# A change to a kernel

A Trainium2 kernel in Tile. Each change is traced through the code before it is run; then its result is given, and at the end why.

## The inputs

From the reference program:

~~~python
D_MODEL = 1024
BATCH = 1
SEQ = 256
DEPTH = 2
HEAD_DIM = 64
Q_BLOCK = 128
GLA_HEADS = 4
GLA_DK = 64
GLA_DV = 128
GLA_GATE_RANK = 16
GLA_GATE_TAU = 16.0
GLA_CHUNK = 64
DSA_HEADS = 8
IDX_HEADS = 8
IDX_DIM = 64
DSA_TOPK_MAX = 256
FOX_HEADS = 8
FORGET_BIAS_MEAN = 2.0
DIL_HEADS = 8
DIL_PATTERNS = ((128, 1), (512, 4), (2048, 16))
REL_BUCKETS = 32
REL_MAX_DIST = 2048
REL_HEADS = 8
D_FF = 2816
N_EXPERTS = 8
TOP_K = 2
D_FF_EXPERT = 3584
ALPHA = (2 * DEPTH) ** 0.25
BETA = (8 * DEPTH) ** -0.25
LN_EPS = 1e-5
AB_SPLITS = (GLA_HEADS * GLA_DK, GLA_HEADS * GLA_DK, GLA_HEADS * GLA_DV, GLA_HEADS * GLA_DV, GLA_GATE_RANK,
             DSA_HEADS * HEAD_DIM, DSA_HEADS * HEAD_DIM, DSA_HEADS * HEAD_DIM,
             IDX_HEADS * IDX_DIM, IDX_DIM, IDX_HEADS)
CD_SPLITS = (FOX_HEADS * HEAD_DIM, FOX_HEADS * HEAD_DIM, FOX_HEADS * HEAD_DIM, FOX_HEADS,
             DIL_HEADS * HEAD_DIM, DIL_HEADS * HEAD_DIM, DIL_HEADS * HEAD_DIM)
W_AB = sum(AB_SPLITS)
def setup_inputs(seed=0):
    out = dict(first_inputs(seed))
    for name, value in second_inputs(seed + 1).items():
        if name != "x":
            out[name + "_2"] = value
    return out
def setup_inputs(seed=0):
    import zlib
    import numpy as np
    out = dict(_drawn_inputs(seed))
    spreads = {}
    factors = {'b_gate_a': 4.054,
     'g_norm_a': 8.0,
     'b_forget': 33.664,
     'mix_norm_g_2': 5.167,
     'conv_b_2': 9.813,
     'conv_ln_g_2': 18.81,
     'conv_ln_b_2': 19.562,
     'ffn_norm_g_2': 3.972,
     'final_norm_g_2': 7.738}
    for name, (base, spread) in spreads.items():
        noise = np.random.default_rng([zlib.crc32(name.encode()), seed]).standard_normal(out[name].shape)
        drawn = base * np.exp(spread * noise) if base else spread * noise
        out[name] = jnp.asarray(drawn.astype(out[name].dtype))
    for name, factor in factors.items():
        out[name] = (out[name] * factor).astype(out[name].dtype)
    return out
~~~

## The kernel

This version passes the check below. Parts that the changes do not touch are left out, as marked.

~~~python
import math
from contextlib import ExitStack
import numpy as np
import concourse.bass as bass
import concourse.tile as tile
from concourse import mybir
from concourse._compat import with_exitstack
F32 = mybir.dt.float32
F32R = mybir.dt.float32r
BF16 = mybir.dt.bfloat16
I32 = mybir.dt.int32
U32 = mybir.dt.uint32
AF = mybir.ActivationFunctionType
ALU = mybir.AluOpType
AX = mybir.AxisListType
P = 128
D = 1024
T = 256
NEG = -1e30
ALPHA = 4.0 ** 0.25
FF = 2816
FFE = 3584
NE = 8
R_RAW = 3
N_SPLIT = 3
AHEAD = 2
NATIVE2 = ()
class Stream:
    def __init__(self, tc, raw_pool, pool, blocks, n_raw=R_RAW, n_split=N_SPLIT, ahead=AHEAD, native=()):
        self.tc, self.nc = tc, tc.nc
        self.raw_slots = [(raw_pool, "wraw")] * n_raw
        self.split_slots = [pool] * n_split
        self.blocks, self.native = blocks, native
        self.base_ahead = ahead
        self.ready, self.raws = [], []
        self.n_raw = self.n_used = 0
        self.more_raw = self.more_split = ([], 0)
        self.first = False
    def more(self, blocks, *pools):
        self.more_raw = ([(p, t) for p, t, n in pools for _ in range(n)], self.n_used + blocks)
    def wider(self, blocks, pool, n):
        self.more_split = ([pool] * n, self.n_used + blocks)
    @staticmethod
    def _slot(base, more, i):
        slots = base + more[0] if i < more[1] else base
        return slots[i % len(slots)]
    def _load(self):
        pool, tag = self._slot(self.raw_slots, self.more_raw, self.n_raw)
        raw = pool.tile([P, 2048], F32, tag=tag, name="wraw")
        for c in self._parts(self.n_raw):
            self.nc.sync.dma_start(raw[:, c], self.blocks[self.n_raw][:, c])
        self.n_raw += 1
        self.raws.append(raw)
    def _parts(self, i):
        return [slice(0, 2048)] if i else [slice(0, 1024), slice(1024, 2048)]
    def _split(self):
        nc = self.nc
        i = self.n_used + len(self.ready)
        raw = self.raws.pop(0)
        if i in self.native:
            self.ready.append((raw, None))
            return
        pool = self._slot(self.split_slots, self.more_split, i)
        wh = pool.tile([P, 2048], F32R, tag="wh", name="wh")
        wl = pool.tile([P, 2048], F32R, tag="wl", name="wl")
        for c in self._parts(i):
            nc.scalar.activation(wh[:, c], raw[:, c], AF.Copy)
            nc.vector.tensor_tensor(wl[:, c], raw[:, c], wh[:, c].bitcast(F32), op=ALU.subtract)
        self.ready.append((wh, wl))
    def take(self):
        if self.first:
            with self.tc.high_priority():
                self._fill()
        else:
            self._fill()
        self.n_used += 1
        return self.ready.pop(0)
    def _fill(self):
        n = len(self.blocks)
        deep = len(self.raw_slots)
        if self.n_used < self.more_raw[1]:
            deep = max(deep, min(deep + len(self.more_raw[0]), self.more_raw[1] - self.n_used))
        while self.n_raw < min(self.n_used + deep, n):
            self._load()
        ahead = self.base_ahead
        if self.n_used < self.more_split[1]:
            ahead += len(self.more_split[0])
        while self.n_used + len(self.ready) < min(self.n_used + 1 + ahead, self.n_raw):
            self._split()
@with_exitstack
def tile_model(ctx, tc, io, out, upto=None):
    nc = tc.nc
    cp = ctx.enter_context(tc.tile_pool(name="cp", bufs=1))
    xp = ctx.enter_context(tc.tile_pool(name="xp", bufs=6))
    rawp = ctx.enter_context(tc.tile_pool(name="rawp", bufs=R_RAW))
    wp = ctx.enter_context(tc.tile_pool(name="wp", bufs=N_SPLIT))
    sp = ctx.enter_context(tc.tile_pool(name="sp", bufs=4))
    ps = ctx.enter_context(tc.tile_pool(name="ps", bufs=1, space=bass.MemoryType.PSUM))
    def ffn_order(w1, w3, w2, n, lag=1):
        r = []
        for j in range(n):
            r += [w1[j], w3[j]]
            if j >= lag:
                r.append(w2[j - lag])
        return r + [w2[j] for j in range(n - lag, n)]
    NF, NM = FF // 256, FFE // 256
# ... lines 107 to 111 left out
    order += moe_order
    second = len(order)
    order += [io["w_in2"][i] for i in range(10)] + [io["w_out2"][i] for i in range(4)]
    order += ffn_order(io["w1_2"], io["w3_2"], io["w2_2"], NF)
    ws = Stream(tc, rawp, wp, order, native=[second + i for i in NATIVE2])
    groups = {"acc": (0, 1, 2, 3), "mm": (4, 5, 6, 7), "lg4": (0, 1, 2, 3), "lg": (2, 3), "ppt": (4, 5), "po": (6,),
              "pj": (7,), "acc0": (0, 1), "acc1": (2, 3)}
    turns = {g: 0 for g in groups}
    def bank(group, name):
        i = groups[group][turns[group] % len(groups[group])]
        turns[group] += 1
        return ps.tile([P, 512], F32, tag="bank%d" % i, name=name)
    def mmt(name="mm"):
        return bank("mm", name)
    def mm(o, l, r, start, stop):
        nc.tensor.matmul(o, l, r, start=start, stop=stop, skip_group_check=True)
    def mm3(o, lh, ll, rh, rl, start, stop):
        mm(o, lh, rh, start, False)
        mm(o, lh, rl, False, False)
        mm(o, ll, rh, False, stop)
    def split_to(oh, ol, src):
        nc.scalar.activation(oh, src, AF.Copy)
        nc.vector.tensor_tensor(ol, src, oh.bitcast(F32), op=ALU.subtract)
    def tok(tt):
        return slice(tt * P, (tt + 1) * P)
    def half(nh):
        return slice(nh * 512, (nh + 1) * 512)
    def load_const(pool, name):
        ap = io[name]
        t = pool.tile(list(ap.shape), F32, tag=name, name=name, bufs=1)
        nc.gpsimd.dma_start(t, ap)
        return t
    def bcast(pool, ap, name):
        t = pool.tile([P, D], F32, tag=name, name=name, bufs=1)
        nc.gpsimd.dma_start(t, ap.partition_broadcast(P))
        return t
    def ln_params(pool, gi):
        return bcast(pool, io["ln_g"][gi], "lng"), bcast(pool, io["ln_b"][gi], "lnb")
    def transpose_tile(src, tt, oh, ol, full=None, group="mm"):
        for kk in range(2):
            pt = bank(group, "ptr")
            for j in range(4):
                k = kk * 4 + j
                nc.tensor.transpose(pt[:, tok(j)], src[:, tok(k)], ident)
            v = pt.rearrange("p (j t) -> p j t", j=4)
            ks = slice(kk * 4, kk * 4 + 4)
            split_to(oh[:, ks, tok(tt)], ol[:, ks, tok(tt)], v)
            if full is not None:
                nc.scalar.activation(full[:, ks, tok(tt)], v, AF.Copy)
    def new_xT():
        h = xp.tile([P, 8, T], F32R, tag="b8", name="xTh")
        l = xp.tile([P, 8, T], F32R, tag="b8", name="xTl")
        return h, l
    def new_oT():
        h = xp.tile([P, 8, T], F32R, tag="b8", name="oTh")
        l = xp.tile([P, 8, T], F32R, tag="b8", name="oTl")
        return h, l
    def take8():
        return [w if w is None else w.rearrange("p (k n) -> p k n", k=8) for w in ws.take()]
    def take2():
        return [w.rearrange("p (k n) -> p k n", k=2) for w in ws.take()]
    def proj_cols(xT, full=None, group="mm"):
        wh, wl = take8()
        o = bank(group, "pc")
        for ct in range(2):
            for k in range(8):
                oc = o[:, ct * 256:(ct + 1) * 256]
                if wl is None:
                    mm(oc, wh[:, k, tok(ct)], full[:, k, :], k == 0, k == 7)
                else:
                    mm3(oc, wh[:, k, tok(ct)], wl[:, k, tok(ct)], xT[0][:, k, :], xT[1][:, k, :], k == 0, k == 7)
        return o.rearrange("p (c t) -> p c t", c=2)
    def proj_tok(xT, n=1, group="mm"):
        w_ = [take8() for _ in range(n)]
        o_ = [bank(group, "pt") for _ in range(n)]
        for tt in range(2):
            for (wh, wl), o in zip(w_, o_):
                for k in range(8):
                    mm3(o[:, tt * 256:(tt + 1) * 256], xT[0][:, k, tok(tt)], xT[1][:, k, tok(tt)],
                        wh[:, k, :], wl[:, k, :], k == 0, k == 7)
        o_ = [o.rearrange("p (c t) -> p c t", c=2) for o in o_]
        return o_ if n > 1 else o_[0]
    def proj_small(xT, w, name):
        o = mmt("psm")
        for k in range(8):
            for i, (a, b) in enumerate(((0, 0), (0, 1), (1, 1), (1, 0))):
                mm(o[:8, :T], w[a][:, k, :], xT[b][:, k, :], k == 0 and i == 0, k == 7 and i == 3)
        s_ = sp.tile([8, T], F32, tag="psm", name="psm", bufs=1)
        nc.vector.tensor_copy(s_, o[:8, :T])
        r = mmt(name)[:, :16].rearrange("p (t h) -> p t h", t=2)
        for tt in range(2):
            nc.tensor.transpose(r[:, tt, :], s_[:, tok(tt)], ident[:8, :8])
        return r
    def out_mms(acc, oT, w, k0, tt, first, last):
        for kk in range(2):
            for nh in range(2):
                mm3(acc[nh], oT[0][:, k0 + kk, tok(tt)], oT[1][:, k0 + kk, tok(tt)],
                    w[0][:, kk, half(nh)], w[1][:, kk, half(nh)], first and kk == 0, last and kk == 1)
    def new_acc(t):
        return [bank("acc%d" % t, "acc%d" % nh) for nh in range(2)]
    def rstd_of(var, eps, scale=1.0, n=1):
        v = sp.tile([P, n], F32, tag="rs_a%d" % n, name="rs_a")
        nc.gpsimd.tensor_scalar(v, var, scale, eps, op0=ALU.mult, op1=ALU.add)
        r = sp.tile([P, n], F32, tag="rs_b%d" % n, name="rs_b")
        nc.gpsimd.tensor_tensor(r, v, mhalf[:, :n], op=ALU.pow)
        return r
    def residual_ln(pool, x, acc, params, xn, tt, xT):
        with tc.high_priority():
            _residual_ln(pool, x, acc, params, xn, tt, xT)
    def _residual_ln(pool, x, acc, params, xn, tt, xT):
        g, b = params
        r = pool.tile([P, D], F32, tag="r", name="r", bufs=2)
        s2 = sp.tile([P, 2], F32, tag="s2", name="s2")
# ... lines 225 to 227 left out
        nmu = sp.tile([P, 1], F32, tag="nmu", name="nmu")
        nc.vector.scalar_tensor_tensor(nmu, s2[:, 0:1], s2[:, 1:2], mrow, op0=ALU.add, op1=ALU.mult)
        ss = sp.tile([P, 1], F32, tag="ss", name="ss")
        nc.scalar.activation(xn[:, tt], r, AF.Square, bias=nmu, scale=1.0, accum_out=ss)
        rs = rstd_of(ss, 1e-5, 1.0 / D)
        for nh in range(2):
            c = half(nh)
            nc.vector.scalar_tensor_tensor(r[:, c], r[:, c], nmu, g[:, c], op0=ALU.add, op1=ALU.mult)
            nc.vector.scalar_tensor_tensor(xn[:, tt, c], r[:, c], rs, b[:, c], op0=ALU.mult, op1=ALU.add)
        transpose_tile(xn[:, tt], tt, *xT, group="acc%d" % tt)
    def rms_tile(pool, h, g, o):
        ss = sp.tile([P, 1], F32, tag="ss", name="ss")
        nc.scalar.activation(o, h, AF.Square, accum_out=ss)
        rs = rstd_of(ss, 1e-6, 1.0 / D)
        nc.vector.scalar_tensor_tensor(o, h, rs, g, op0=ALU.mult, op1=ALU.mult)
    def ffn(fp, fr, fw, xT, n, finish):
        accs = [new_acc(0), new_acc(1)]
        ws.more(3 * n, (fr, "wraw", 4))
        ws.wider(3 * n, fw, 1)
        ws.first = False
        def silu(h1):
            s1 = fp.tile([P, 2, 256], F32, tag="s1", name="s1")
            nc.scalar.activation(s1, h1, AF.Silu)
            return s1
        def gate(s1, h3):
            a = fp.tile([P, 2, 256], F32, tag="a", name="a")
            nc.vector.tensor_tensor(a, s1, h3, op=ALU.mult)
            return a
        def turn(a):
            pt = mmt("pa")
            for ft in range(2):
                for tt in range(2):
                    nc.tensor.transpose(pt[:, tok(ft * 2 + tt)], a[:, tt, tok(ft)], ident)
            ah = fp.tile([P, 2, T], F32R, tag="ah", name="ah")
            al = fp.tile([P, 2, T], F32R, tag="al", name="al")
            split_to(ah, al, pt.rearrange("p (f t) -> p f t", f=2))
            return ah, al
        h1, h3 = proj_tok(xT, 2)
        a = gate(silu(h1), h3)
        for j in range(1, n):
            s1 = silu(proj_tok(xT))
            aT = turn(a)
            a = gate(s1, proj_tok(xT))
            w = take2()
            if j < n - 1:
                for tt in range(2):
                    out_mms(accs[tt], aT, w, 0, tt, j == 1, False)
        w1 = take2()
        out_mms(accs[0], aT, w, 0, 0, False, False)
        aT1 = turn(a)
        out_mms(accs[0], aT1, w1, 0, 0, False, True)
        finish(0, accs[0])
        out_mms(accs[1], aT, w, 0, 1, False, False)
        out_mms(accs[1], aT1, w1, 0, 1, False, True)
        finish(1, accs[1])
    def make_rows(mk, oh, table, which):
        pb = mmt("pb")
        mm(pb[:8, :384], tabs[:, table, :], oh, True, True)
        sb = mk([8, 384], "sb")
        nc.vector.tensor_copy(sb, pb[:8, :384])
        scr = tc.dram_tile([8, 384], F32, name="scr%d" % which)
        nc.gpsimd.dma_start(scr, sb)
        rows = tc.dram_tile([P, 3072], F32, name="rows%d" % which)
        nc.gpsimd.dma_start(rows, scr.rearrange("h m -> (h m)").partition_broadcast(P))
        return rows
    def load_strip(pool, rows):
        st = pool.tile([P, 8, 256], F32, tag="strip", name="strip")
        src = bass.AP(tensor=rows.tensor, offset=rows.offset + 127, ap=[[3071, P], [384, 8], [1, 256]])
        nc.gpsimd.dma_start(st, src)
        return st
    def attention(mk, mkT, qT, kT, v, strip, extra, oT, k0, lg="lg", on_act=False):
        zs = {}
        def scores(tt, q):
            S = P * (tt + 1)
            lgs = [bank(lg, "lg").rearrange("p (i s) -> p i s", i=2) for _ in range(2)]
            for i in range(2):
                hp = 2 * q + i
                for j in range(2):
                    r = slice(j * 64, j * 64 + 64)
                    mm(lgs[j][:, i, :S], qT[r, hp, tok(tt)], kT[r, hp, :S], True, extra is None)
                if extra:
                    for j in range(2):
                        l, r = extra(hp * 2 + j, tt)
                        mm(lgs[j][:, i, :S], l, r, False, True)
            zs[tt, q] = []
            for j in range(2):
                z = mk([P, 2, 256], "z")
                mx = sp.tile([P, 2], F32, tag="mx", name="mx")
                nm = sp.tile([P, 2], F32, tag="nm", name="nm")
                sm = sp.tile([P, 2], F32, tag="sm", name="sm")
                rs = sp.tile([P, 2], F32, tag="rsm", name="rsm")
                for i in range(2):
                    h = (2 * q + i) * 2 + j
                    nc.vector.tensor_tensor_reduce(z[:, i, :S], lgs[j][:, i, :S], strip(h)[:, 256 - S:], 1.0, -3e38,
                                                   op0=ALU.add, op1=ALU.max, accum_out=mx[:, i:i + 1])
                nc.vector.tensor_scalar(nm, mx, -1.0, None, op0=ALU.mult)
                for i in range(2):
                    nc.scalar.activation(z[:, i, :S], z[:, i, :S], AF.Exp, bias=nm[:, i:i + 1], scale=1.0,
                                         accum_out=sm[:, i:i + 1])
                nc.vector.reciprocal(rs, sm)
                for i in range(2):
                    if on_act:
                        nc.scalar.activation(z[:, i, :S], z[:, i, :S], AF.Copy, scale=rs[:, i:i + 1])
                    else:
                        nc.vector.tensor_scalar(z[:, i, :S], z[:, i, :S], rs[:, i:i + 1], None, op0=ALU.mult)
                zs[tt, q].append(z)
        def values(tt, q):
            pTs = []
            for z in zs.pop((tt, q)):
                pt = bank("ppt", "ppt")
                for i in range(2):
                    for st in range(tt + 1):
                        nc.tensor.transpose(pt[:, tok(i * (tt + 1) + st)], z[:, i, tok(st)], ident)
                pT = mkT([P, 4 * P], "pT")
                n = 2 * (tt + 1) * P
                nc.scalar.activation(pT[:, :n], pt[:, :n], AF.Copy)
                pTs.append(pT)
            po = bank("po", "po")[:, :T].rearrange("p (i t) -> p i t", i=2)
            for i in range(2):
                for st in range(tt + 1):
                    for j in range(2):
                        h = (2 * q + i) * 2 + j
                        mm(po[j * 64:(j + 1) * 64, i, :], v[:, st, h * 64:(h + 1) * 64],
                           pTs[j][:, tok(i * (tt + 1) + st)], st == 0, st == tt)
            c = slice(k0 + 2 * q, k0 + 2 * q + 2)
            split_to(oT[0][:, c, tok(tt)], oT[1][:, c, tok(tt)], po)
        return scores, values
    STEPS = ((0, 0), (0, 1), (1, 0), (1, 1))
    class Mix:
        def __init__(self, oT, finish):
            self.oT, self.finish = oT, finish
            self.w, self.acc = [], [None, None]
        def part(self, tt, i):
            if i == 0:
                self.acc[tt] = new_acc(tt)
            if i == len(self.w):
                self.w.append(take2())
            out_mms(self.acc[tt], self.oT, self.w[i], 2 * i, tt, i == 0, i == 3)
            if i == 3:
                self.finish(tt, self.acc[tt])
    def neg_log_sigmoid(mk, o, xin, shape):
        ab, e, u, c = [mk(shape, "ls" + n) for n in ("ab", "e", "u", "c")]
        eng = nc.vector
        nc.scalar.activation(ab, xin, AF.Abs)
        nc.scalar.activation(c, xin, AF.Copy)
        nc.scalar.activation(e, ab, AF.Exp, scale=-1.0)
        eng.tensor_tensor(ab, ab, c, op=ALU.subtract)
        eng.tensor_scalar(u, e, 1.0, None, op0=ALU.add)
        eng.tensor_scalar(c, u, -1.0, None, op0=ALU.add)
        eng.tensor_tensor(e, e, c, op=ALU.subtract)
        nc.scalar.activation(u, u, AF.Ln)
        nc.scalar.activation(c, u, AF.Exp, scale=-1.0)
# ... lines 380 to 383 left out
    def stop(name, t):
        if upto == name:
            for tt in range(2):
                nc.sync.dma_start(out[tok(tt), :], t[:, tt, :])
            return True
        return False
    x = xp.tile([P, 2, D], F32, tag="b8", name="x0")
    ident = cp.tile([P, P], F32, tag="ident", name="ident")
    with tc.high_priority():
        nc.sync.dma_start(x[:, 0], io["x"][0:P, :])
        nc.sync.dma_start(ident, io["c_ident"])
        nc.sync.dma_start(x[:, 1], io["x"][P:2 * P, :])
    mhalf = cp.tile([P, 4], F32, tag="mhalf", name="mhalf")
    nc.gpsimd.memset(mhalf, -0.5)
    mrow = cp.tile([P, 1], F32, tag="mrow", name="mrow")
    nc.gpsimd.memset(mrow, -1.0 / D)
    xT = new_xT()
    for tt in range(2):
# ... lines 402 to 405 left out
    nident = cp.tile([P, P], BF16, tag="nident", name="nident")
    nc.vector.tensor_scalar(nident, ident, NEG, None, op0=ALU.mult)
    with tc.tile_pool(name="l0", bufs=1) as lp:
        def t2(shape, name):
            return lp.tile(shape, F32, tag="t2", name=name, bufs=4)
        oT = new_oT()
        sel = lp.tile([P, 2, 256], BF16, tag="sel", name="sel")
        qT = lp.tile([P, 4, T], F32, tag="qT", name="qT")
        kT = lp.tile([P, 4, T], F32, tag="kT", name="kT")
        vb = lp.tile([P, 2, 512], F32, tag="vb", name="vb")
        with tc.tile_pool(name="gla", bufs=1) as gp:
            def g2(shape, name):
                return gp.tile(shape, F32, tag="g2", name=name, bufs=4)
# ... lines 419 to 421 left out
            gnorm = gp.tile([P, P], F32, tag="gnorm", name="gnorm")
# ... lines 423 to 427 left out
            kiT = gp.tile([P, T], F32, tag="kiT", name="kiT")
            nc.scalar.activation(kiT, misc[:, 0, :], AF.Copy)
            gw = gp.tile([P, T], F32, tag="gw", name="gw")
# ... lines 431 to 433 left out
            qiT = gp.tile([P, 4, T], F32, tag="qiT", name="qiT")
# ... lines 435 to 437 left out
            wi = gp.tile([P, 2, 8], F32, tag="wi", name="wi")
# ... lines 439 to 444 left out
            for tt in range(2):
                S = P * (tt + 1)
                sc = gp.tile([P, 256], F32, tag="sc", name="sc", bufs=2)
# ... lines 448 to 463 left out
                for r in range(8):
                    m8 = sp.tile([P, 8], F32, tag="m8", name="m8")
# ... lines 466 to 478 left out
            va = gp.tile([P, 2, 512], F32, tag="va", name="va")
            for i in range(2):
                nc.scalar.activation(va[:, :, i * 256:(i + 1) * 256], proj_tok(xT), AF.Copy)
            sg = gp.tile([P, 2, 512], F32, tag="sg", name="sg")
# ... lines 483 to 487 left out
            for tt in range(2):
                QK = gp.tile([P, 2, 7, P], F32, tag="QK", name="QK")
                QX = gp.tile([P, 2, P], F32, tag="QX", name="QX", bufs=2)
                E2 = gp.tile([P, 2, 8, P], F32, tag="E2", name="E2")
                for pr in range(2):
                    gt = g[:, tt, tok(pr)]
                    for hf in range(2):
                        pe = mmt("pe")
                        if hf == 0:
                            mm(pe, gt, cE[:, 0:4, :], True, True)
                        else:
                            mm(pe[:, :384], gt, cE[:, 4:7, :], True, True)
                            mm(pe[:, 384:], gt, cE[:, 7 + tt, :], True, True)
                        nc.scalar.activation(E2[:, pr, hf * 4:(hf + 1) * 4, :], pe.rearrange("p (l t) -> p l t", l=4), AF.Exp)
                for lv in range(7):
# ... lines 503 to 506 left out
                    nc.vector.tensor_tensor(ov[:, :, :, 1, :], ev[:, :, :, 1, :], qv[:, :, :, 1, :], op=ALU.mult)
                nc.vector.tensor_tensor(QX, E2[:, :, 7, :], (kaT if tt == 0 else qaT)[:, :, tok(tt)], op=ALU.mult)
                xl.append(QX)
                at = t2([P, 4, P], "AT")
                nc.gpsimd.memset(at, 0.0)
                for lp2 in range(4):
                    pas = [bank("acc", "pA").rearrange("p (l a t) -> p l a t", l=2, a=2) for _ in range(2)]
                    for l in range(2):
                        lv = lp2 * 2 + l
                        for pr in range(2):
                            for j in range(2):
                                r = slice(j * 64, j * 64 + 64)
                                if lv < 7:
                                    mm(pas[j][:, l, pr, :], QK[r, pr, lv, :], QK[r, pr, lv, :], True, True)
                                else:
                                    mm(pas[j][:, l, pr, :], kaT[r, pr, tok(tt)], qaT[r, pr, tok(tt)], True, True)
                    for j in range(2):
# ... lines 524 to 528 left out
            for i in range(2):
                nc.scalar.activation(qT[:, 2 * i:2 * i + 2, :], proj_cols(xT), AF.Copy, scale=0.125)
            cross = g2([P, 4, P], "cross")
            pxs = [mmt("pX")[:, :T].rearrange("p (a t) -> p a t", a=2) for _ in range(2)]
# ... lines 533 to 538 left out
            for tt in range(2):
# ... lines 540 to 545 left out
                ss = sp.tile([P, 4], F32, tag="ssg", name="ssg")
                o_s = g2([P, 4, P], "o_s")
                sq = g2([P, P], "sq")
                nc.scalar.activation(o_s, po.rearrange("p (h v) -> p h v", h=4), AF.Copy)
                for h in range(4):
                    nc.scalar.activation(sq, o_s[:, h, :], AF.Square, accum_out=ss[:, h:h + 1])
                rs = rstd_of(ss, 1e-5, 1.0 / P, n=4)
                for h in range(4):
                    nc.vector.scalar_tensor_tensor(o_s[:, h, :], o_s[:, h, :], rs[:, h:h + 1], sg[:, tt, tok(h)],
                                                   op0=ALU.mult, op1=ALU.mult)
                pt = mmt("pgt")
                for h in range(4):
                    nc.tensor.transpose(pt[:, tok(h)], o_s[:, h, :], ident)
                split_to(oT[0][:, 0:4, tok(tt)], oT[1][:, 0:4, tok(tt)], pt.rearrange("p (h t) -> p h t", h=4))
            for i in range(2):
                nc.scalar.activation(kT[:, 2 * i:2 * i + 2, :], proj_cols(xT), AF.Copy)
        with tc.tile_pool(name="t0", bufs=1) as tp, tc.tile_pool(name="t0w", bufs=2) as wo:
            lnp = ln_params(tp, 0)
            oh = tp.tile([33, 2, 384], F32, tag="oh", name="oh")
            nc.gpsimd.dma_start(oh, io["c_oh"][:, 1:3, :])
            ws.wider(6, wo, 2)
            xn = xp.tile([P, 2, D], F32, tag="b8", name="xn")
            xT2 = new_xT()
            scores, values = attention(t2, lambda sh, n: tp.tile(sh, F32, tag="r", name=n, bufs=2), qT, kT, vb,
                                       lambda h: strip[:, h, :], lambda h, tt: (nident, sel[:, tt, :P * (tt + 1)]), oT, 4)
            mix = Mix(oT, lambda tt, acc: residual_ln(tp, x, acc, lnp, xn, tt, xT2))
            for i in range(2):
                scores(0, i)
                nc.scalar.activation(vb[:, :, i * 256:(i + 1) * 256], proj_tok(xT, group="pj"), AF.Copy)
            values(0, 0)
            mix.part(0, 0)
# ... lines 577 to 579 left out
            scores(1, 1)
            ws.first = False
            mix.part(0, 2)
            values(1, 0)
# ... lines 584 to 588 left out
            x = xn
            rows += [make_rows(t2, oh[:, i, :], i, i + 1) for i in range(2)]
    if stop("l0mix", x):
        return
    with tc.tile_pool(name="f0", bufs=2) as fp, tc.tile_pool(name="f0r", bufs=4) as fr, tc.tile_pool(name="f0w", bufs=1) as fw:
        lnp = ln_params(fp, 1)
        xn = xp.tile([P, 2, D], F32, tag="b8", name="xn")
# ... lines 596 to 600 left out
    with tc.tile_pool(name="l1", bufs=1) as lp:
        def t2(shape, name):
            return lp.tile(shape, F32, tag="t2", name=name, bufs=6)
        strip = load_strip(lp, rows[1])
        oT = new_oT()
        ws.first = True
        with tc.tile_pool(name="fox", bufs=1) as gp:
            cF = load_const(gp, "c_F")
            bf = gp.tile([P, 8], F32, tag="bf", name="bf")
# ... lines 610 to 612 left out
            wfh = gp.tile([P, 8, 8], F32R, tag="wfh", name="wfh")
            wfl = gp.tile([P, 8, 8], F32R, tag="wfl", name="wfl")
            split_to(wfh, wfl, wfr)
            R16 = gp.tile([16, 256], F32, tag="R16", name="R16")
            L16 = gp.tile([16, 8, 256], F32, tag="L16", name="L16")
            def forget():
                pf = proj_small(xT, (wfh, wfl), "pf")
                fb = gp.tile([P, 2, 8], F32, tag="fb", name="fb")
                nc.vector.tensor_tensor(fb, pf, bf[:, None, :].to_broadcast([P, 2, 8]), op=ALU.add)
                L = gp.tile([P, 2, 2, 16], F32, tag="L", name="L")
                nc.gpsimd.memset(L, 0.0)
                neg_log_sigmoid(lambda sh, n: gp.tile(sh, F32, tag=n, name=n), L[:, :, 0, 0:8], fb, [P, 2, 8])
                nc.vector.tensor_scalar(L[:, :, 1, 8:16], L[:, :, 0, 0:8], -1.0, None, op0=ALU.mult)
                for s, o in ((0, None), (1, None)):
# ... lines 627 to 629 left out
                    if s == 0:
                        nc.vector.tensor_scalar(R16, pF[:16, :256], c16[:, 0:1], None, op0=ALU.add)
                    else:
                        for h in range(8):
                            nc.vector.tensor_scalar(L16[:, h, :], pF[:16, :256], c16[:, 1:2], c16[:, 2 + h:3 + h],
                                                    op0=ALU.add, op1=ALU.mult)
            qT = gp.tile([P, 4, T], F32, tag="qT", name="qT")
            kT = gp.tile([P, 4, T], F32, tag="kT", name="kT")
            v = gp.tile([P, 2, 512], F32, tag="v", name="v")
            qT2 = lp.tile([P, 4, T], F32, tag="qT", name="qT2")
            kT2 = lp.tile([P, 4, T], F32, tag="kT", name="kT2")
            v2 = lp.tile([P, 2, 512], F32, tag="v", name="v2")
            def cols(t, i, scale, group="mm"):
                nc.scalar.activation(t[:, 2 * i:2 * i + 2, :], proj_cols(xT, group=group), AF.Copy, scale=scale)
            for i, o in enumerate(proj_tok(xT, 2)):
                nc.scalar.activation(v[:, :, i * 256:(i + 1) * 256], o, AF.Copy)
            for i, o in enumerate(proj_tok(xT, 2)):
                nc.scalar.activation(v2[:, :, i * 256:(i + 1) * 256], o, AF.Copy)
            forget()
            for i in range(2):
# ... lines 650 to 658 left out
                more[i]()
                if i:
                    values(*STEPS[i - 1])
            values(*STEPS[3])
        with tc.tile_pool(name="t1", bufs=1) as tp, tc.tile_pool(name="t1w", bufs=2) as wo:
            lnp = ln_params(tp, 2)
            ws.wider(4, wo, 2)
            xn = xp.tile([P, 2, D], F32, tag="b8", name="xn")
            xT = new_xT()
            scores, values = attention(t2, t2, qT2, kT2, v2, lambda h: strip[:, h, :], None, oT, 4)
            mix = Mix(oT, lambda tt, acc: residual_ln(tp, x, acc, lnp, xn, tt, xT))
            scores(0, 0)
            mix.part(0, 0)
            scores(0, 1)
            values(0, 0)
            mix.part(0, 1)
            scores(1, 0)
            values(0, 1)
            ws.first = False
            mix.part(0, 2)
            scores(1, 1)
            values(1, 0)
            mix.part(0, 3)
            values(1, 1)
            for i in range(4):
# ... lines 684 to 687 left out
    with tc.tile_pool(name="moe", bufs=1) as mp, tc.tile_pool(name="moe2", bufs=2) as m2, ExitStack() as mctx:
# ... lines 689 to 691 left out
        wrh = mp.tile([P, 8, 8], F32R, tag="wrh", name="wrh")
        wrl = mp.tile([P, 8, 8], F32R, tag="wrl", name="wrl")
        split_to(wrh, wrl, wrr)
        pr = proj_small(xT, (wrh, wrl), "pr")
        lgt = mp.tile([P, 2, 8], F32, tag="lgt", name="lgt")
        sel = mp.tile([P, 2, 8], F32, tag="msel", name="msel")
        comb = mp.tile([P, 2, 8], F32, tag="comb", name="comb")
        for tt in range(2):
            nc.vector.tensor_copy(lgt[:, tt, :], pr[:, tt, :])
            m8 = sp.tile([P, 8], F32, tag="m8", name="m8")
            nc.vector.max(m8, lgt[:, tt, :])
            t8 = sp.tile([P, 8], F32, tag="t8", name="t8")
            nc.gpsimd.memset(t8, 3e38)
            nc.vector.tensor_copy(t8[:, 0:2], m8[:, 0:2])
            wk = sp.tile([P, 8], F32, tag="wk", name="wk")
            nc.vector.match_replace(wk, t8, lgt[:, tt, :], -3e38)
            nc.vector.tensor_scalar(sel[:, tt, :], wk, -3e38, None, op0=ALU.is_equal)
            nm = sp.tile([P, 1], F32, tag="nm1", name="nm1")
            nc.vector.tensor_scalar(nm, m8[:, 0:1], -1.0, None, op0=ALU.mult)
            ex = sp.tile([P, 8], F32, tag="ex8", name="ex8")
            nc.scalar.activation(ex, lgt[:, tt, :], AF.Exp, bias=nm, scale=1.0)
            dn = sp.tile([P, 1], F32, tag="dn", name="dn")
            nc.vector.tensor_tensor(ex, ex, sel[:, tt, :], op=ALU.mult)
            nc.vector.tensor_reduce(dn, ex, axis=AX.X, op=ALU.add)
            rd = sp.tile([P, 1], F32, tag="rd", name="rd")
            nc.vector.reciprocal(rd, dn)
            nc.vector.tensor_scalar(comb[:, tt, :], ex, rd, None, op0=ALU.mult)
        pq = mmt("pq")[:, :16].rearrange("p (t h) -> p t h", t=2)
        mm(pq[:, 0, :], tri[:, 0, :], sel[:, 0, :], True, True)
        mm(pq[:, 1, :], tri[:, 0, :], sel[:, 1, :], True, False)
        mm(pq[:, 1, :], tri[:, 1, :], sel[:, 0, :], False, True)
        pos = mp.tile([P, 2, 8], F32, tag="pos", name="pos")
        off = mp.tile([P, 2, 8], F32, tag="off", name="off")
        nc.vector.tensor_scalar(off, sel, -1e4, 1e4, op0=ALU.mult, op1=ALU.add)
        nc.vector.tensor_tensor(pos, pq, off, op=ALU.add)
        xh = xp.tile([P, 2, D], F32R, tag="b8", name="xh")
        xl_ = xp.tile([P, 2, D], F32R, tag="b8", name="xl")
        y = xp.tile([P, 2, D], F32, tag="b8", name="y")
        for tt in range(2):
            split_to(xh[:, tt], xl_[:, tt], x[:, tt])
            nc.scalar.activation(y[:, tt], x[:, tt], AF.Copy, scale=ALPHA)
        def gather(e, base):
            Pm = m2.tile([P, 2, P], F32R, tag="Pm", name="Pm")
            for tt in range(2):
                nc.vector.tensor_scalar(Pm[:, tt, :], iota[:, base:base + P], pos[:, tt, e:e + 1], None, op0=ALU.is_equal)
            xg = m2.tile([P, D], F32, tag="xg", name="xg", bufs=1)
            for nh in range(2):
                pgx = mmt("pgx")
                for tt in range(2):
                    mm(pgx, Pm[:, tt, :], xh[:, tt, half(nh)], tt == 0, False)
                    mm(pgx, Pm[:, tt, :], xl_[:, tt, half(nh)], False, tt == 1)
                nc.scalar.activation(xg[:, half(nh)], pgx, AF.Copy)
            eT = (m2.tile([P, 8, P], F32R, tag="eTh", name="eTh"), m2.tile([P, 8, P], F32R, tag="eTl", name="eTl"))
            for kk in range(2):
                pgt = mmt("pgt")
                for j in range(4):
                    nc.tensor.transpose(pgt[:, tok(j)], xg[:, tok(kk * 4 + j)], ident)
                ks = slice(kk * 4, kk * 4 + 4)
                split_to(eT[0][:, ks, :], eT[1][:, ks, :], pgt.rearrange("p (j t) -> p j t", j=4))
            ppt = mmt("ppm")
            for tt in range(2):
                nc.tensor.transpose(ppt[:, tok(tt)], Pm.bitcast(F32)[:, tt, :], ident)
            PT = m2.tile([P, 2, P], F32R, tag="PT", name="PT")
            nc.vector.tensor_copy(PT, ppt[:, :T].rearrange("p (t s) -> p t s", t=2))
            return eT, PT
        def scatter(e, PT, acc):
            oh_ = m2.tile([P, 2, 512], F32R, tag="oeh", name="oeh", bufs=1)
            ol_ = m2.tile([P, 2, 512], F32R, tag="oel", name="oel", bufs=1)
            for nh in range(2):
                split_to(oh_[:, nh], ol_[:, nh], acc[nh])
            for tt in range(2):
                for nh in range(2):
                    py = mmt("py")
                    mm(py, PT[:, tt, :], oh_[:, nh], True, False)
                    mm(py, PT[:, tt, :], ol_[:, nh], False, True)
                    nc.vector.scalar_tensor_tensor(y[:, tt, half(nh)], py, comb[:, tt, e:e + 1], y[:, tt, half(nh)],
                                                   op0=ALU.mult, op1=ALU.add)
        def experts(st, base):
            eTs, accs_ = {0: gather(0, base)}, {}
            def down(e, j, aT):
                if j == 0:
                    accs_[e] = new_acc(e % 2)
                wh, wl = [w.rearrange("p (k n) -> p k n", k=2) for w in st.take()]
                for kk in range(2):
                    for nh in range(2):
                        mm3(accs_[e][nh], aT[0][:, kk, :], aT[1][:, kk, :], wh[:, kk, half(nh)], wl[:, kk, half(nh)],
                            j == 0 and kk == 0, j == NM - 1 and kk == 1)
                if j == NM - 1:
                    with tc.high_priority():
                        scatter(e, eTs.pop(e)[1], accs_.pop(e))
            def turn(a):
                pt = mmt("mpt")
                for ft in range(2):
                    nc.tensor.transpose(pt[:, tok(ft)], a[:, tok(ft)], ident)
                ah = m2.tile([P, 2, P], F32R, tag="mah", name="mah")
                al = m2.tile([P, 2, P], F32R, tag="mal", name="mal")
                split_to(ah, al, pt[:, :256].rearrange("p (f t) -> p f t", f=2))
                return ah, al
            gated, turned = None, None
            for e in range(NE):
                for j in range(NM):
                    eT, _ = eTs[e]
                    hh = mmt("hh")
                    nxt = None
                    for w in range(2):
                        wh, wl = [w_.rearrange("p (k n) -> p k n", k=8) for w_ in st.take()]
                        for k in range(8):
                            mm3(hh[:, w * 256:(w + 1) * 256], eT[0][:, k, :], eT[1][:, k, :], wh[:, k, :], wl[:, k, :],
                                k == 0, k == 7)
                        if w == 0 and gated is not None:
                            nxt = (gated[0], gated[1], turn(gated[2]))
                    s1 = m2.tile([P, 256], F32, tag="ms1", name="ms1")
                    nc.scalar.activation(s1, hh[:, :256], AF.Silu)
                    a = m2.tile([P, 256], F32, tag="ma", name="ma")
                    nc.vector.tensor_tensor(a, s1, hh[:, 256:], op=ALU.mult)
                    if turned is not None:
                        down(*turned)
                    if j == NM - 4 and e + 1 < NE:
                        eTs[e + 1] = gather(e + 1, base)
                    gated, turned = (e, j, a), nxt
            nxt = (gated[0], gated[1], turn(gated[2]))
            down(*turned)
            down(*nxt)
        pc = mmt("pcnt")[:, :8]
        mm(pc, tri[:, 1, :], sel[:, 0, :], True, False)
        mm(pc, tri[:, 1, :], sel[:, 1, :], False, True)
        cnt = mp.tile([P, 1], F32, tag="cnt", name="cnt")
        nc.vector.tensor_reduce(cnt, pc, axis=AX.X, op=ALU.max)
        cnti = mp.tile([P, 1], I32, tag="cnti", name="cnti")
        nc.vector.tensor_copy(cnti, cnt)
        with tc.tile_pool(name="moer", bufs=4) as mr:
            ws.first = False
            ws.more(3 * NE * NM, (mr, "wraw", 4), (xp, "b8", 3))
            experts(ws, 0)
        lnpool = mctx.enter_context(tc.tile_pool(name="lnm", bufs=1))
        lnp = ln_params(lnpool, 3)
        mixg = bcast(lnpool, io["mix_g"], "mixg")
        rv = nc.values_load(cnti[0:1, 0:1], min_val=0, max_val=256)
        with tc.If(rv > P):
            with tc.tile_pool(name="over", bufs=1) as op:
                experts(Stream(tc, op, op, moe_order, 1, 1, 0), P)
        x = xp.tile([P, 2, D], F32, tag="b8", name="x4")
        xT = new_xT()
        xTf = xp.tile([P, 8, T], F32, tag="b8", name="xTf") if NATIVE2 else None
        g, b = lnp
        with tc.tile_pool(name="rms1", bufs=2) as tp:
            with tc.high_priority():
                for tt in range(2):
                    st = sp.tile([P, 2, 6], F32, tag="bnst", name="bnst")
                    for nh in range(2):
                        nc.vector.bn_stats(st[:, nh, :], y[:, tt, half(nh)])
                    mv = sp.tile([P, 2], F32, tag="bnmv", name="bnmv")
                    nc.vector.bn_aggr(mv, st)
                    rs = rstd_of(mv[:, 1:2], 1e-5)
                    nc.vector.scalar_tensor_tensor(y[:, tt], y[:, tt], mv[:, 0:1], g, op0=ALU.subtract, op1=ALU.mult)
                    nc.vector.scalar_tensor_tensor(x[:, tt], y[:, tt], rs, b, op0=ALU.mult, op1=ALU.add)
                    if upto != "l1":
                        u = tp.tile([P, D], F32, tag="u", name="u")
                        rms_tile(tp, x[:, tt], mixg, u)
                        transpose_tile(u, tt, *xT, full=xTf)
    if stop("l1", x):
        return
    with tc.tile_pool(name="s1", bufs=1) as lp:
        def t2(shape, name):
            return lp.tile(shape, F32, tag="t2", name=name, bufs=6)
        cw = load_const(lp, "conv_w")
        cpar = load_const(lp, "conv_p")
        strip = load_strip(lp, rows[2])
        c512 = lp.tile([P, P], F32, tag="c512", name="c512")
        nc.gpsimd.memset(c512, 1.0 / 512.0)
        ones = lp.tile([P, P], F32, tag="ones", name="ones")
        nc.gpsimd.memset(ones, 1.0)
        oT = new_oT()
        ug = lp.tile([P, 4, 30 + T], F32, tag="ug", name="ug")
        nc.gpsimd.memset(ug[:, :, 0:30], 0.0)
        ga = lp.tile([P, 4, T], F32, tag="ga", name="ga")
        cv = lp.tile([P, 4, T], F32, tag="cv", name="cv")
        ws.first = True
        for ct in range(4):
            o = proj_cols(xT, xTf)
            nc.scalar.activation(ga[:, ct, :], o[:, 0, :], AF.Sigmoid)
            nc.vector.tensor_tensor(ug[:, ct, 30:], ga[:, ct, :], o[:, 1, :], op=ALU.mult)
        qT = lp.tile([P, 4, T], F32, tag="qT", name="qT")
        kT = lp.tile([P, 4, T], F32, tag="kT", name="kT")
        for i in range(2):
            nc.scalar.activation(qT[:, 2 * i:2 * i + 2, :], proj_cols(xT, xTf), AF.Copy, scale=0.125)
        for i in range(2):
            nc.scalar.activation(kT[:, 2 * i:2 * i + 2, :], proj_cols(xT, xTf), AF.Copy)
        v = lp.tile([P, 2, 512], F32, tag="v", name="v")
        scores, values = attention(t2, t2, qT, kT, v, lambda h: strip[:, h, :], None, oT, 0, on_act=True)
        def conv(ct):
            nc.scalar.activation(cv[:, ct, :], ug[:, ct, 0:T], AF.Identity, bias=cpar[:, 0, ct:ct + 1], scale=cw[:, ct, 0:1])
            for j in range(1, 31):
                nc.vector.scalar_tensor_tensor(cv[:, ct, :], ug[:, ct, j:j + T], cw[:, ct, j:j + 1], cv[:, ct, :],
                                               op0=ALU.mult, op1=ALU.add)
        for i, step in enumerate(STEPS):
            conv(i)
            scores(*step)
            if i < 2:
                nc.scalar.activation(v[:, :, i * 256:(i + 1) * 256], proj_tok(xT, group="pj"), AF.Copy)
            if i:
                values(*STEPS[i - 1])
        with tc.tile_pool(name="t2", bufs=1) as tp, tc.tile_pool(name="t2w", bufs=1) as wo:
            ffng = bcast(tp, io["ffn_g"], "ffng")
            ws.wider(4, wo, 1)
            xn = xp.tile([P, 2, D], F32, tag="b8", name="h1")
            xT = new_xT()
            def finish(tt, acc):
                for nh in range(2):
                    nc.vector.tensor_tensor(xn[:, tt, half(nh)], x[:, tt, half(nh)], acc[nh], op=ALU.add)
                u = tp.tile([P, D], F32, tag="u", name="u", bufs=2)
                rms_tile(tp, xn[:, tt], ffng, u)
                transpose_tile(u, tt, *xT, group="acc%d" % tt)
            mix = Mix(oT, finish)
            pmu = bank("pj", "pmu")
            for ct in range(4):
                mm(pmu[:, :T], c512, cv[:, ct, :], ct == 0, ct == 3)
            nc.vector.tensor_tensor(cv, cv, pmu[:, None, :T].to_broadcast([P, 4, T]), op=ALU.subtract)
            nc.scalar.activation(ga, cv, AF.Square)
            values(*STEPS[3])
# ... lines 912 to 916 left out
            vr = sp.tile([P, 2], F32, tag="vr", name="vr")
            nc.vector.tensor_copy(vr, pvr[:, 0:2])
            rs = rstd_of(vr, 1e-5, n=2)
            mix.part(0, 1)
            dg = lp.tile([P, 2, P], F32, tag="dg", name="dg")
            prs = bank("pj", "prs")
            for tt in range(2):
                nc.vector.tensor_scalar(dg[:, tt, :], ident, rs[:, tt:tt + 1], None, op0=ALU.mult)
                mm(prs[:, tok(tt)], ones, dg[:, tt, :], True, True)
            nc.vector.tensor_tensor(cv, cv, prs[:, None, :T].to_broadcast([P, 4, T]), op=ALU.mult)
            for ct in range(4):
                nc.scalar.activation(cv[:, ct, :], cv[:, ct, :], AF.Silu, bias=cpar[:, 2, ct:ct + 1],
                                     scale=cpar[:, 1, ct:ct + 1])
                split_to(oT[0][:, 4 + ct, :], oT[1][:, 4 + ct, :], cv[:, ct, :])
            ws.first = False
            for part in ((1, 0), (1, 1), (0, 2), (0, 3), (1, 2), (1, 3)):
                mix.part(*part)
# ... lines 934 to 936 left out
    with tc.tile_pool(name="f2", bufs=2) as fp, tc.tile_pool(name="f2r", bufs=4) as fr, tc.tile_pool(name="f2w", bufs=1) as fw:
        fing = bcast(fp, io["fin_g"], "fing")
        def last(tt, acc):
            r = fp.tile([P, D], F32, tag="r", name="r")
            for nh in range(2):
                nc.vector.tensor_tensor(r[:, half(nh)], x[:, tt, half(nh)], acc[nh], op=ALU.add)
            o = fp.tile([P, D], F32, tag="o", name="o", bufs=1)
            rms_tile(fp, r, fing, o)
            nc.sync.dma_start(out[tok(tt), :], o)
        ffn(fp, fr, fw, xT, NF, last)
def _buckets(max_dist, dist):
    f = np.float32
    d = np.maximum(dist, 1).astype(f)
    large = 16 + (np.log(d / f(16)) / f(math.log(max_dist / 16)) * f(16)).astype(np.int32)
    large = np.minimum(large, 31)
    return np.where(dist < 16, np.maximum(dist, 0), large)
def _constants():
# ... lines 954 to 960 left out
    E = np.zeros((P, 9, P), f)
    M = np.zeros((P, 8, P), f)
# ... lines 963 to 984 left out
    F = np.zeros((P, 384), f)
# ... lines 986 to 1001 left out
def _kn(w):
    n = w.shape[1] // 256
    return np.ascontiguousarray(w.reshape(8, P, n, 256).transpose(2, 1, 0, 3)).reshape(n, P, 2048)
def _k2(w):
    n = w.shape[0] // 256
    return np.ascontiguousarray(w.reshape(n, 2, P, 1024).transpose(0, 2, 1, 3)).reshape(n, P, 2048)
# ... lines 1008 to 1050 left out
def build(arrays, upto=None):
    import concourse.bacc as _bacc
    nc = _bacc.Bacc("TRN2", target_bir_lowering=False, num_devices=1)
    io = {n: nc.dram_tensor("in_" + n + "_dram", a.shape, mybir.dt.from_np(a.dtype), kind="ExternalInput").ap()
          for n, a in arrays.items()}
    out = nc.dram_tensor("out_0_dram", (T, D), F32, kind="ExternalOutput").ap()
    with tile.TileContext(nc) as tc:
        tile_model(tc, io, out, upto)
    return nc
def kernel(**inputs):
    from concourse.bass_utils import run_bass_kernel_spmd as _run
    arrays = _layout(inputs)
    nc = build(arrays)
    r = _run(nc, [{"in_" + n + "_dram": a for n, a in arrays.items()}], core_ids=[0])
    return r.results[0]["out_0_dram"].reshape(1, T, D)
~~~

## The check

Each version is built for the chip and then run in the instruction-level simulator with its race detector on. The run must end, and the outputs must be finite and agree with the reference within bounds. A version can fail by a data race, a semaphore race, a deadlock, NaN or inf, wrong values, a read of memory that it has not written, or a refusal by the build. The simulator fills memory that was never written with NaN and refuses most reads of bytes that still belong to an earlier tile. Tile gives a tile its slot at its first write; tiles of one tag take their slots in the order in which the code first writes them, while other ready work may be reordered; a deadlock over slots is found when the kernel is built. The race detector takes semaphore waits and drains, with what follows from them, as order. Queue order serves between TensorE's matmuls and transposes, except in the row-tile case below; on another engine it does not order a compute instruction's write after an earlier compute instruction's read, whatever the distance. It also counts as data races, when nothing orders them, two engines on one PSUM bank and 32-partition quadrant, reads included; two matmuls from different row tiles of one tiling mode into one bank and quadrant; and two Pool instructions in which different Q7 cores both read or both write the same 16 partitions, the cores being counted from each operand's start partition. A wait on an engine's compute instruction covers its earlier compute instructions. Most reads of SBUF or PSUM bytes last written under another tensor's name are refused, padding included.

## Change 1, to the kernel above

~~~diff
--- before.py
+++ after.py
@@ -36,6 +36,8 @@
         self.n_raw = self.n_used = 0
         self.more_raw = self.more_split = ([], 0)
         self.first = False
+        self.limit = len(blocks)
+        self.after = []
     def more(self, blocks, *pools):
         self.more_raw = ([(p, t) for p, t, n in pools for _ in range(n)], self.n_used + blocks)
     def wider(self, blocks, pool, n):
@@ -63,10 +65,21 @@
         pool = self._slot(self.split_slots, self.more_split, i)
         wh = pool.tile([P, 2048], F32R, tag="wh", name="wh")
         wl = pool.tile([P, 2048], F32R, tag="wl", name="wl")
-        for c in self._parts(i):
-            nc.scalar.activation(wh[:, c], raw[:, c], AF.Copy)
-            nc.vector.tensor_tensor(wl[:, c], raw[:, c], wh[:, c].bitcast(F32), op=ALU.subtract)
+        with ExitStack() as queued:
+            for ins in self.after:
+                queued.enter_context(self.tc.issue_after(ins.ins))
+            for c in self._parts(i):
+                nc.scalar.activation(wh[:, c], raw[:, c], AF.Copy)
+                nc.vector.tensor_tensor(wl[:, c], raw[:, c], wh[:, c].bitcast(F32), op=ALU.subtract)
         self.ready.append((wh, wl))
+    def hold(self, n=0):
+        self.limit = self.n_used + n
+    def resume(self, after=(), n=None):
+        self.after = after
+        if n is not None:
+            self.hold(n)
+            self._fill()
+        self.limit = self.n_used + n if n is not None else len(self.blocks)
     def take(self):
         if self.first:
             with self.tc.high_priority():
@@ -85,7 +98,7 @@
         ahead = self.base_ahead
         if self.n_used < self.more_split[1]:
             ahead += len(self.more_split[0])
-        while self.n_used + len(self.ready) < min(self.n_used + 1 + ahead, self.n_raw):
+        while self.n_used + len(self.ready) < min(self.n_used + 1 + ahead, self.n_raw, self.limit):
             self._split()
 @with_exitstack
 def tile_model(ctx, tc, io, out, upto=None):
@@ -131,7 +144,7 @@
         mm(o, ll, rh, False, stop)
     def split_to(oh, ol, src):
         nc.scalar.activation(oh, src, AF.Copy)
-        nc.vector.tensor_tensor(ol, src, oh.bitcast(F32), op=ALU.subtract)
+        return nc.vector.tensor_tensor(ol, src, oh.bitcast(F32), op=ALU.subtract)
     def tok(tt):
         return slice(tt * P, (tt + 1) * P)
     def half(nh):
@@ -239,7 +252,7 @@
         ss = sp.tile([P, 1], F32, tag="ss", name="ss")
         nc.scalar.activation(o, h, AF.Square, accum_out=ss)
         rs = rstd_of(ss, 1e-6, 1.0 / D)
-        nc.vector.scalar_tensor_tensor(o, h, rs, g, op0=ALU.mult, op1=ALU.mult)
+        return nc.vector.scalar_tensor_tensor(o, h, rs, g, op0=ALU.mult, op1=ALU.mult)
     def ffn(fp, fr, fw, xT, n, finish):
         accs = [new_acc(0), new_acc(1)]
         ws.more(3 * n, (fr, "wraw", 4))
@@ -668,6 +681,7 @@
             scores, values = attention(t2, t2, qT2, kT2, v2, lambda h: strip[:, h, :], None, oT, 4)
             mix = Mix(oT, lambda tt, acc: residual_ln(tp, x, acc, lnp, xn, tt, xT))
             scores(0, 0)
+            ws.hold(4)
             mix.part(0, 0)
             scores(0, 1)
             values(0, 0)
@@ -728,8 +742,9 @@
         xl_ = xp.tile([P, 2, D], F32R, tag="b8", name="xl")
         y = xp.tile([P, 2, D], F32, tag="b8", name="y")
         for tt in range(2):
-            split_to(xh[:, tt], xl_[:, tt], x[:, tt])
+            done = split_to(xh[:, tt], xl_[:, tt], x[:, tt])
             nc.scalar.activation(y[:, tt], x[:, tt], AF.Copy, scale=ALPHA)
+        ws.resume([done], 1)
         def gather(e, base):
             Pm = m2.tile([P, 2, P], F32R, tag="Pm", name="Pm")
             for tt in range(2):
@@ -822,6 +837,8 @@
         with tc.tile_pool(name="moer", bufs=4) as mr:
             ws.first = False
             ws.more(3 * NE * NM, (mr, "wraw", 4), (xp, "b8", 3))
+            ws.resume()
+            ws.limit = second
             experts(ws, 0)
         lnpool = mctx.enter_context(tc.tile_pool(name="lnm", bufs=1))
         lnp = ln_params(lnpool, 3)
@@ -847,7 +864,10 @@
                     nc.vector.scalar_tensor_tensor(x[:, tt], y[:, tt], rs, b, op0=ALU.mult, op1=ALU.add)
                     if upto != "l1":
                         u = tp.tile([P, D], F32, tag="u", name="u")
-                        rms_tile(tp, x[:, tt], mixg, u)
+                        done = rms_tile(tp, x[:, tt], mixg, u)
+                    if tt == 0:
+                        ws.resume([done])
+                        ws._fill()
                         transpose_tile(u, tt, *xT, full=xTf)
     if stop("l1", x):
         return
~~~

### Trace

1. The diff, in order.
 - `Stream.__init__`: new Python fields `limit = len(blocks)` and `after = []`.
 - `_split`: the ACT/DVE pair that writes `wh`, `wl` (tags "wh"/"wl", [128, 2048]) is traced inside `issue_after(ins.ins)` contexts.
 - New `hold` and `resume`: they set `limit` and `after`, and may call `_fill`.
 - `_fill`: the split loop is also bounded by `self.limit`.
 - `split_to`, `rms_tile`: they return their last VectorE instruction.
 - Layer 1 mix: `ws.hold(4)` after `scores(0, 0)`.
 - MoE head: `done = split_to(...)`, then `ws.resume([done], 1)`.
 - Before `experts(ws, 0)`: `ws.resume()` and `ws.limit = second`.
 - Final MoE norm: `done = rms_tile(...)`, a new `if tt == 0:` with `ws.resume([done])` and `ws._fill()`, followed by the context line `transpose_tile(u, tt, *xT, full=xTf)`. This concerns tiles `u` and `xT` (tag "b8").

2. `hold(4)`: can `take` pop an empty `ready`? Let n_used be N. `Mix.part` takes a block when `i == len(self.w)`, so at most four times in this mix. On the first take, `n_raw` reaches N+3 and the split bound is min(N+5, N+3, N+4) = N+3, giving three ready. A middle take, n_used = N+2: the bound is min(N+7, N+5, N+4) = N+4, so two are ready before the pop. The last, n_used = N+3: the bound is N+4, one ready. The list is never empty; `self.limit = self.n_used + n` with n = 4 closes it.

3. `ws.resume([done], 1)` at the MoE head. `proj_small` takes nothing, so n_used = N+4 = M and `ready` is empty. `hold(1)` gives limit M+1; `_fill` loads raws up to M+3 and splits exactly one block. The `wl` subtraction is queued after `done`, the VectorE subtraction into `xl_[:, 1]`. Could that be circular? `done` needs x and the slots of `xh` and `xl_`; it does not need block M's `wh` or `wl`, since the first reader of block M is in `experts`. The live "b8" tiles are x, the xT pair, `xh`, `xl_` and `y`: six for `bufs=6`, as many as there are slots. No cycle appears.

4. `ws.resume()` clears `after` and sets `limit` to all blocks; `ws.limit = second` then bounds the splits. `experts` takes 3·8·14 = 336 blocks, and `moe_order` ends at `second`. Last take: n_used = second−1 and the bound is `second`, so one block is ready. The middle takes see limits far above 1 + ahead. Raws: at n_used = second−1, `deep` = max(3, min(10, 1)) = 3, so raws run to index second+1. `_slot` puts indexes ≥ `second` in the base `rawp` slots, since `more_raw[1]` equals `second`. Thus the unsplit raws kept over the tail are in `rawp`, not in the closed `moer` pool. This place closes.

5. The overflow block builds its own `Stream(tc, op, op, moe_order, 1, 1, 0)`, whose `limit` is its own `len(blocks)` and whose `after` is empty. With ahead 0 each take loads one raw, splits one and pops one. No edge reaches across the `tc.If`.

6. Final norm, tt = 0: `done` is the `scalar_tensor_tensor` that writes `u`. `ws.resume([done])` lifts the limit; `_fill` loads index second+2 (third distinct slot modulo 3) and splits up to three blocks, second to second+2, into `wp` with its three slots. All expert readers of those slots were traced earlier, so nothing waits on later code. `after` stays set to an instruction already traced, so later splits gain only a backward edge on VectorE. `upto` is None, so `done` is bound. Legality is unchanged, as the split operands are the same.

7. Next, where does `transpose_tile` belong? Its line has 24 columns of indentation, as do `u = ...`, `ws.resume([done])` and `ws._fill()`. Formerly it sat under `if upto != "l1":`, so it ran for both tt. The new `if tt == 0:` at 20 columns comes between, so the line is now in that body. Trip tt = 0: `transpose_tile(u, 0, ...)` writes `oh[:, ks, tok(0)]` and `ol[:, ks, tok(0)]`, tokens 0–127 of each of 8 k. Trip tt = 1: `u` is written and nothing transposes it. Tokens 128–255 of both xT tiles get no write.

8. Does anything else write that half before the first read? `xT = new_xT()` just above makes two [128, 8, 256] tiles in `xp`; the only writer printed for them is `transpose_tile`. `xTf` is None, because `NATIVE2 = ()`. The next use is in pool "s1": `o = proj_cols(xT, xTf)`, ct = 0. Since `wl` is not None it runs `mm3(oc, ..., xT[0][:, k, :], xT[1][:, k, :], ...)`, whose moving operand covers all 256 tokens. For k = 0, columns 128–255, i.e. 512 bytes per partition at offset 512, are unwritten under this tile's name. A later rebinding of `xT` in pool "t2" comes after these reads.

9. What do those bytes hold? "b8" has six slots and was used by many tiles before (x0, earlier xT, oT, xn, xh, xl_, and wraw through `(xp, "b8", 3)`). The slot therefore carries bytes last written under an earlier tile's name. The check refuses such a read, before any value would matter; were the bytes never written they would be NaN. Tile's semaphores follow writes that exist and cannot supply a missing one.

10. Could something fail earlier? The limits (steps 2 to 4) never starve `take`, the slots show no cycle, and no new PSUM user or cross-engine pair is added. The dead second `u` simply has no reader; `tp` has two buffers. The omitted parts do not touch this xT.

11. Forecast: the stream hold and resume logic closes, while the transpose swallowed by `if tt == 0:` is met on every schedule at the first `proj_cols` of the second stage. The matmul there reads the half of xT that still belongs to an earlier "b8" tile, so the run is expected to stop at that read.

Verdict before the run: it reads memory that it has not written, or goes out of bounds (chance of passing: 2 in 100).

### Result

The version read memory that it had not written, or went out of bounds.

~~~text
RuntimeError: Attempt to read data for sbuf tensor xTh_26317 (id: 3617) accessed memory that's potentially conflicting with
  - wraw_15295 (line 51, id: 2047)
~~~

## Trying a fix

Steps 7 to 9 found this fault: `xTh_26317` (id 3617) is `xT[0]`, whose tokens 128–255 stay unwritten, and `wraw_15295` (line 51, id 2047) is the earlier tile on those bytes. `transpose_tile` must run for both `tt`; dedenting it suffices, with the stream resume nested in `upto != "l1"`.

~~~diff
--- before.py
+++ after.py
@@ -866,7 +866,7 @@
                         u = tp.tile([P, D], F32, tag="u", name="u")
                         done = rms_tile(tp, x[:, tt], mixg, u)
-                    if tt == 0:
-                        ws.resume([done])
-                        ws._fill()
+                        if tt == 0:
+                            ws.resume([done])
+                            ws._fill()
                         transpose_tile(u, tt, *xT, full=xTf)
     if stop("l1", x):
~~~

Both trips of `tt` now transpose, so all 256 tokens of both xT tiles are written before `proj_cols`. The remaining risk is the held stream: three splits are traced before the first transpose and use the three `wp` slots, whose expert readers are all earlier, and `done` needs none of them. The edges point backward only. A second fault hidden behind the refused read is possible but none is visible. Chance of passing: 90 in 100.

The patched version passed the check.

The run confirms that filling both halves of xT removes the refused read; the patched version was not run on a chip. The patch cures the fault, keeps the whole change and adds no order. "dedenting it suffices" does not describe the edit: the `transpose_tile` line keeps its indentation, and `if tt == 0:` with its two calls moves one level deeper. The kept `hold` and `resume` lines were run only together, so no run tests one of them alone.

## Why change 1 failed

The rule comes from the check's text: most reads of SBUF or PSUM bytes last written under another tensor's name are refused, so a tile that takes over a used slot must be written over all that such a read covers. Before the change, `transpose_tile` stood directly under `if upto != "l1":` and ran for both tt, which filled all 256 tokens of both xT tiles.

A chip would be harmed too (not run): it would multiply by stale bytes of an earlier tile and go on with wrong values.

The trace in hindsight. The forecast before the first run was right. Step 7 decided it, by placing `transpose_tile` inside the new `if tt == 0:` body, and step 8 holds: no other printed writer fills that half before the first read. Step 9 named `wraw` among the earlier holders of such a slot. The recounts hold: bounds N+3, N+4, N+4; 336 blocks; `deep` 3 at the last expert take. The failing run settles steps 2 to 6 only so far as it reached that read without an earlier failure; the patched version, which keeps those lines, passed the check. Step 4 rests on the unseen `moe_order` having 336 blocks, though `ws.more(3 * NE * NM, ...)` agrees.

To carry over. When a diff inserts an `if` above an unchanged line in a per-tile loop, check by indentation which body that line now belongs to and on which trips it still runs. Then check that every slice of the tile it writes is filled before the first full-width read.
